# A change to a kernel

A Trainium2 kernel in raw Bass. Each change is traced through the code before it is run; then its result is given, and at the end why.

## The inputs

From the reference program:

~~~python
D_MODEL = 1024
BATCH = 1
SEQ = 256
DEPTH = 2
DEC_BATCH = 8
DEC_SEQ = 4
PAST_LEN = 256
PAGE_SIZE = 128
HEAD_DIM = 64
H_A = 8
H_B = 8
KV_B = 2
G_B = H_B // KV_B
H_IDX = 8
D_IDX = 64
MOBA_BLOCK = 256
MOBA_TOPK = 3
DSA_TOPK = 256
NUM_BUCKETS = 32
MAX_DISTANCE = 128
D_CONV = D_MODEL
CONV_W = 3
N_GROUPS = 4
EXPERTS_PER_GROUP = 8
N_EXPERTS = N_GROUPS * EXPERTS_PER_GROUP
EXPERT_TOPK = 2
D_EXPERT = D_MODEL // 2
EXPERT_ROWS = 128
MOBA_Q_CHUNK = 32
DSA_Q_CHUNK = 128
LN_EPS = 1e-5
N_ATTN_LAYERS = (DEPTH + 1) // 2
N_CONV_LAYERS = DEPTH // 2
ATTN_COLS = (H_A * HEAD_DIM, H_A * HEAD_DIM, H_A * HEAD_DIM,
             H_B * HEAD_DIM, KV_B * HEAD_DIM, KV_B * HEAD_DIM,
             H_IDX * D_IDX, D_IDX, H_IDX)
ATTN_SPLITS = tuple(int(s) for s in np.cumsum(ATTN_COLS)[:-1])
ATTN_IN = sum(ATTN_COLS)
ATTN_OUT = (H_A + H_B) * HEAD_DIM
kernel_name = 'hybrid_moba_dsa_shortconv_hmoe_step'
F32 = jnp.float32
~~~

The reference program's inputs, by name, type and shape:

~~~text
x_prompt: float32 [1, 256, 1024]
x_sample: float32 [8, 4, 1024]
cache_k_a: float32 [1, 20, 128, 8, 64]
cache_v_a: float32 [1, 20, 128, 8, 64]
cache_k_b: float32 [1, 20, 128, 2, 64]
cache_v_b: float32 [1, 20, 128, 2, 64]
cache_k_idx: float32 [1, 20, 128, 64]
state_conv: float32 [1, 8, 2, 1024]
page_table: int32 [8, 2]
rel_bias: float32 [32, 16]
w_attn_in: float32 [1, 1024, 2888]
w_attn_out: float32 [1, 1024, 1024]
w_conv_in: float32 [1, 1024, 3072]
conv_w: float32 [1, 3, 1024]
w_conv_out: float32 [1, 1024, 1024]
w_router_group: float32 [2, 1024, 4]
b_router_group: float32 [2, 4]
w_router_expert: float32 [2, 1024, 32]
b_router_expert: float32 [2, 32]
w_exp_gate: float32 [2, 32, 1024, 512]
w_exp_up: float32 [2, 32, 1024, 512]
w_exp_down: float32 [2, 32, 512, 1024]
ln_g: float32 [2, 2, 1024]
ln_b: float32 [2, 2, 1024]
~~~

## The kernel

This version passes the check below. Parts that the changes do not touch are left out, as marked.

~~~python
import math
from contextlib import ExitStack
import numpy as np
import concourse.bass as bass
from concourse import mybir
F32 = mybir.dt.float32
I32 = mybir.dt.int32
U32 = mybir.dt.uint32
ALU = mybir.AluOpType
ACT = mybir.ActivationFunctionType
AX = mybir.AxisListType
D = 1024
DC = D // 128
SEQ = 256
DEC_B, DEC_T = 8, 4
NS = DEC_B * DEC_T
NTOK = SEQ + NS
TILES = [(0, 128), (128, 128), (256, NS)]
DEPTH = 2
ALPHA = (2 * DEPTH) ** 0.25
EPS = 1e-5
PAST, PAGE = 256, 128
N_PAGES = PAST // PAGE
NK_S = PAST + DEC_T
HD, HA, HB, KVB, HI = 64, 8, 8, 2, 8
HEADS = HA + HB
# ... lines 27 to 32 left out
QK_SCALE = 1.0 / math.sqrt(HD)
NEG, TAKEN = -1e30, -3e38
ATTN_IN = 2888
NE, NG, EPG, FE = 32, 4, 8, 512
FC = FE // 128
CAP = 64
PASSES = -(-NTOK // CAP)
SLOTS = PASSES * NE * CAP
DIST0 = PAST + DEC_T - 1
TABLE_W = 388
# ... lines 43 to 63 left out
        tok = (4 * g + b) * DEC_T + q
# ... lines 65 to 85 left out
def build_in(nc, t, ctx, stage):
    def sem(name):
        return ctx.enter_context(nc.semaphore(name))
    TOTAL = 53200
    mem = ctx.enter_context(nc.sbuf_tensor("mem", [128, TOTAL], F32))
    def region(lo, hi):
        at = [lo]
        def take(*dims):
            n = int(np.prod(dims))
            a = mem[:, at[0]:at[0] + n]
            at[0] += n + n % 2
            assert at[0] <= hi, (lo, hi, at[0])
            names = "abcd"[:len(dims)]
            if len(dims) > 1:
                sizes = {x: d for x, d in zip(names[:-1], dims)}
                a = a.rearrange("p (" + " ".join(names) + ") -> p " + " ".join(names), **sizes)
            return a
        return take
    SLOT = 3 * DC * FE
    S0 = TOTAL - 3 * SLOT
    WORK = 9350
    common = region(0, WORK)
    CST = common(C_STAY)
    X = common(3, D)
    XT = common(DC, NTOK)
# ... lines 111 to 121 stand in the diff
    slots = [mem[:, S0 + k * SLOT:S0 + (k + 1) * SLOT] for k in range(3)]
    WG = [s[:, 0:4096].rearrange("p (c f) -> p c f", c=DC) for s in slots]
    WU = [s[:, 4096:8192].rearrange("p (c f) -> p c f", c=DC) for s in slots]
    WD = [s[:, 8192:12288].rearrange("p (c n) -> p c n", c=FC) for s in slots]
    slot0 = region(S0, S0 + SLOT)
# ... lines 127 to 141 stand in the diff
    MX, SUM, RIN = work(32), work(32), work(32)
    SMX, SSUM, SRIN, MX8, WVT, WV, WM, PGT, PN = work(4), work(4), work(4), work(8), work(8), work(2), work(2, 32), work(16), work(4, 32)
# ... lines 144 to 152 stand in the diff
    ZT, UB, HSB, CB, SCW, SCT, UL = cv(DC, NTOK), cv(2, SEQ + 2 + DEC_B * 6), cv(2, NTOK), cv(2, NTOK), cv(D), cv(DC, 19), cv(DC, 18)
    bank = [ctx.enter_context(nc.psum_tensor(f"bank{i}", [128, 512], F32)) for i in range(8)]
    table_d = nc.dram_tensor("bias_table", [128, 17, TABLE_W], F32).ap()
    xrows_d = [nc.dram_tensor(f"x_rows{i}", [NTOK, D], F32).ap() for i in range(DEPTH)]
    slot_tok_d = [nc.dram_tensor(f"slot_token{i}", [SLOTS, 1], I32).ap() for i in range(DEPTH)]
    yslot_d = [nc.dram_tensor(f"slot_out{i}", [NE * CAP, D], F32).ap() for i in range(DEPTH)]
    ymore_d = [nc.dram_tensor(f"slot_more{i}", [SLOTS - NE * CAP, D], F32).ap() for i in range(DEPTH)]
    ld_const, ld_x, ld_small, ld_rb, ld_ln, ld_pt, ld_wout = (sem("ld_" + n) for n in ("const", "x", "small", "rb", "ln", "pt", "wout"))
    ld_win = [sem(f"ld_win{k}") for k in range(3)]
    st_rows, st_out, st_state, st_tab, ld_bias, ld_state, ld_wco = (sem(n) for n in ("st_rows", "st_out", "st_state", "st_tab", "ld_bias", "ld_state", "ld_wco"))
    act_own, dve_own, pool_own = sem("act_own"), sem("dve_own"), sem("pool_own")
    rb_zero, rb_set, tab_psum, tab_sb = (sem(n) for n in ("rb_zero", "rb_set", "tab_psum", "tab_sb"))
    xT_psum, xT_evac, proj_psum, proj_evac = (sem(n) for n in ("xT_psum", "xT_evac", "proj_psum", "proj_evac"))
    ktok_psum, ktok_evac = sem("ktok_psum"), sem("ktok_evac")
    idx_psum, idx_relu, idx_acc, sel_ready, comb_ready = (sem(n) for n in ("idx_psum", "idx_relu", "idx_acc", "sel_ready", "comb_ready"))
# ... lines 168 to 174 stand in the diff
    smp_scored, smp_exp, smp_p, smp_T, smp_Tevac, smp_O, smp_y = (
        sem("smp_" + n) for n in ("scored", "exp", "p", "T", "Tevac", "O", "y"))
    op_psum, op_added, ln_stat, ln_rstd, ln_done = (sem(n) for n in ("op_psum", "op_added", "ln_stat", "ln_rstd", "ln_done"))
    ro_psum, ro_top, ro_exp, ro_hot, ro_rank, ro_slot = (sem("ro_" + n) for n in ("psum", "top", "exp", "hot", "rank", "slot"))
    st_x, zero_set, st_zero, scattered, ld_tok, tok_f, tok_T, tok_idx = (
        sem(n) for n in ("st_x", "zero_set", "st_zero", "scattered", "ld_tok", "tok_f", "tok_T", "tok_idx"))
# ... lines 181 to 196 stand in the diff
            n[0] += 1
            ins.then_inc(own, 1)
            eng.wait_ge(own, n[0])
        return link
    def wait(eng, s, value):
        if isinstance(value, int) and value <= 0:
            return
# ... lines 204 to 213 stand in the diff
    block = ctx.enter_context(nc.Block())
    @block.sync
    def _(sp):
# ... lines 217 to 221 left out
        for k, (lo, n) in enumerate(W_BLOCKS):
# ... lines 223 to 243 left out
        k_caches = [(t["cache_k_a"].rearrange(pages), 0, 512), (t["cache_k_b"].rearrange(pages), 512, 128),
                    (t["cache_k_idx"].rearrange("l p t d -> (l p) t d"), 640, 64)]
# ... lines 246 to 263 stand in the diff
            sp.dma_start(WU[k], t["w_exp_up"][layer, e].rearrange("(p c) f -> p c f", c=DC)).then_inc(ld_wu[k], 16)
            if free is not None:
                wait(sp, dn_psum, free)
            sp.dma_start(WD[k], t["w_exp_down"][layer, e].rearrange("(c p) n -> p c n", p=128)).then_inc(ld_wd[k], 16)
        def experts(layer):
            base = NE * layer
            sp.wait_ge(ln_done, 6 * layer + 3)
# ... lines 271 to 276 stand in the diff
                for u in range(6):
                    load_expert(layer, i, u, base + number(i, u) - 2)
            for u in range(NE % 6):
# ... lines 280 to 287 stand in the diff
                        sp.dma_start(WG[0], t["w_exp_gate"][layer, e].rearrange("(p c) f -> p c f", c=DC)).then_inc(s["w"], 16)
                        sp.dma_start(WU[0], t["w_exp_up"][layer, e].rearrange("(p c) f -> p c f", c=DC)).then_inc(s["w"], 16)
                        sp.dma_start(WD[0], t["w_exp_down"][layer, e].rearrange("(c p) n -> p c n", p=128)).then_inc(s["w"], 16)
                sp.wait_ge(s["dn"], n_more)
# ... lines 292 to 320 stand in the diff
        sp.dma_start(t["y_sample"].rearrange("b t d -> (b t) d"), X[0:NS, 2, :]).then_inc(st_out, 16)
        sp.wait_ge(st_out, 32)
# ... lines 323 to 329 stand in the diff
            pool.dma_start(slot_tok_d[layer].rearrange("(p n) o -> p (n o)", p=128), ZERO.bitcast(I32)).then_inc(st_zero, 16)
        pool.wait_ge(proj_evac, len(PROJ))
        for u in range(2 * HB):
            h, qt = HA + u // 2, u % 2
            n = 128 * (qt + 1)
# ... lines 335 to 342 stand in the diff
            wait(pool, smp_S, b - 1)
            nc.gpsimd.tensor_copy(KTB[b % 2][:, 0:4, PAST:NK_S], QKVT[:, KA:KA + 4, lo:lo + DEC_T])
# ... lines 345 to 353 left out
        def experts(layer):
# ... lines 355 to 360 left out
            for i, (_, n) in enumerate(TILES):
                for k in range(2):
                    pool.indirect_dma_start(
# ... lines 364 to 391 stand in the diff
                        n = (r - 1) * NE + e
                        pool.wait_ge(s["T"], n)
                        pool.dma_start(IDXC[0:CAP, 0:1].bitcast(I32), slot_tok_d[layer][bass.ds((r * NE + e) * CAP, CAP)]).then_inc(s["tok"], 16)
                        pool.wait_ge(s["tok"], 16 * (n + 1))
# ... lines 396 to 402 stand in the diff
            for k in range(2):
                pool.wait_ge(st_y[k], 16 * (NE // 2) * (layer + 1))
# ... lines 405 to 431 left out
    def _(act):
        link = linker(act, act_own)
        def copy(out, in_):
            return nc.scalar.copy(out, in_)
        def silu(out, in_):
            return nc.scalar.activation(out, in_, ACT.Silu)
# ... lines 438 to 440 left out
        for i in range(DEPTH):
            act.dma_start(WR[:, i, :, 0:NG], t["w_router_group"][i].rearrange("(c p) n -> p c n", p=128)).then_inc(ld_small, 16)
# ... lines 443 to 468 stand in the diff
                rows = TILES[tile][1]
                copy(V[0:rows, tile, col:col + n], src[0:rows, 0:n]).then_inc(proj_evac, 1)
# ... lines 471 to 479 left out
        for i in range(2 * HI):
# ... lines 481 to 483 left out
            nc.scalar.activation(RELU[:, i % 2, 0:n], bank[i % 2][:, 0:n], ACT.Relu).then_inc(idx_relu, 1)
# ... lines 485 to 500 stand in the diff
                copy(YT[:, u // 4, 0:SEQ], bank[4 + (u // 4) % 2][:, 0:SEQ]).then_inc(att_Oevac, 1)
# ... lines 502 to 535 left out
        def experts(layer):
            base = NE * layer
            for i in range(3):
                act.wait_ge(ro_top, 2 * (3 * layer + i) + 1)
                nc.scalar.activation(L8[0:TILES[i][1], 0:NG], L8[0:TILES[i][1], 0:NG], ACT.Exp, bias=GT[0:TILES[i][1], 0:1],
                                     accum_out=GSUM[0:TILES[i][1], i:i + 1]).then_inc(ro_exp, 1)
# ... lines 542 to 573 stand in the diff
                act.wait_ge(st_y[k], 16 * (NE // 2) * (layer + 1))
            with act.If(full > 0):
                with act.Fori(1, PASSES) as r:
# ... lines 577 to 591 stand in the diff
        evac_xT(1)
# ... lines 593 to 611 left out
    def _(dve):
        link = linker(dve, dve_own)
        V_ = nc.vector
# ... lines 615 to 638 left out
        for qt in range(2):
# ... lines 640 to 644 left out
        def score(u):
# ... lines 646 to 669 stand in the diff
        V_.memset(QAS, 0.0)
# ... lines 671 to 732 left out
        def route(layer):
# ... lines 734 to 776 left out
            link(V_.tensor_reduce(GT[0:1, 3:4], bank[7][0:1, 96:128], AX.X, ALU.max))
# ... lines 778 to 794 stand in the diff
                for u in range(6):
# ... lines 796 to 800 left out
            with dve.If(full > 0):
                with dve.Fori(1, PASSES) as r:
# ... lines 803 to 810 stand in the diff
            for i, (_, n) in enumerate(TILES):
                x, y0, y1 = X[0:n, i, :], YG[0:n, 0, :], YG[0:n, 1, :]
                done = 6 * layer + 2 * i
# ... lines 814 to 855 left out
    @block.tensor
# ... lines 857 to 863 stand in the diff
        def transpose_x(k):
# ... lines 865 to 873 left out
        for g, (load, lo, n, chunk, tile, _) in enumerate(PROJ):
# ... lines 875 to 906 left out
        def scores(u):
            h, qt = u // 2, u % 2
            n, p = 128 * (qt + 1), 64 * (h % 2)
            if h < HA:
                q, k = QA + h // 2, KA + h // 2
# ... lines 912 to 925 stand in the diff
            pe.wait_ge(att_Tevac, u + 1)
# ... lines 927 to 929 left out
            out = bank[4 + (h // 2) % 2][64 * (h % 2):64 * (h % 2) + 64, 128 * qt:128 * qt + 128]
# ... lines 931 to 940 stand in the diff
        values(2 * HEADS - 1)
# ... lines 942 to 980 left out
        for j in range(4):
# ... lines 982 to 984 left out
            tr(bank[j][0:NS, 256:384], PN[:, j, :], 128).then_inc(smp_T, 1)
# ... lines 986 to 996 stand in the diff
                for odd in range(2):
# ... lines 998 to 1004 stand in the diff
            last.then_inc(smp_O, 1)
# ... lines 1006 to 1014 left out
        def route(layer):
# ... lines 1016 to 1028 left out
                mm(bank[7][0:n, 32 * i:32 * i + 32], TRI[0:n, 0:n], HOT[0:n, i, :], start=i == 0, stop=True).then_inc(ro_rank, 1)
            for i, (_, n) in enumerate(TILES):
# ... lines 1031 to 1084 stand in the diff
            with pe.If(full > 0):
                with pe.Fori(1, PASSES) as r:
                    with pe.Fori(0, NE) as e:
# ... lines 1088 to 1100 stand in the diff
        pe.wait_ge(smp_y, 1)
# ... lines 1102 to 1161 left out
~~~

## The check

Each version is built for the chip and then run in the instruction-level simulator with its race detector on. The run must end, and the outputs must be finite and agree with the reference within bounds. A version can fail by a data race, a semaphore race, a deadlock, NaN or inf, wrong values, a read of memory that it has not written, or a refusal by the build. The simulator fills memory that was never written with NaN and refuses most reads of bytes that still belong to an earlier tile.

## Change 1, to the kernel above

~~~diff
--- before.py
+++ after.py
@@ -111,11 +111,11 @@
     LNP = common(2, D)
     WR = common(DEPTH, DC, NG + NE)
     RBI = common(DEPTH, NG + NE)
-    SLOTI, SLOTM, TOKI, IDXI, IDXC, FLAG = common(6), common(6), common(3), common(NE), common(2), common(2)
+    SLOTI, SLOTM, TOKI, IDXI, IDXC, FLAG = common(6), common(6), common(3), common(NE // 2), common(4), common(2)
     ZERO = common(SLOTS // 128)
     NEGH, L8, GT, GATE, EF, RK, QQ, SLOTF = common(1), common(8), common(6), common(6), common(6), common(6), common(6), common(6)
     TOP8, GIX, EIX, GSUM, RR, DEN = common(8), common(8), common(8), common(3), common(3), common(3)
-    HOT, HOTK, LG, PEN, RANKT, TKI, TKF = common(3, NE), common(6, NE), common(NG + NE), common(NG), common(NE), common(CAP), common(CAP)
+    HOT, HOTK, LG, PEN, RANKT, TKI, TKF = common(3, NE), common(6, NE), common(NG + NE), common(NG), common(NE), common(2 * CAP), common(2 * CAP)
     STATS, MV, VE, RSTD = common(12), common(3, 2), common(3), common(3)
     ID, TRI, ONE = CST[:, C_ID:C_ID + 128], CST[:, C_TRI:C_TRI + 128], CST[:, C_ONE:C_ONE + 128]
     IOTA = CST[:, C_IOTA:C_IOTA + NE]
@@ -127,15 +127,19 @@
     WOUT, V, KTOK = slot0(DC, D), slot0(3, 648), slot0(3, 704)
     att = region(S0 + SLOT, TOTAL)
     WIN = [att(DC, 512) for _ in range(3)]
-    QKVT, YT, BM = att(19, NTOK), att(DC, NTOK), att(17, 256)
+    att_rest = region(S0 + 2 * SLOT, TOTAL)
+    QKVT, BM = att_rest(19, NTOK), att_rest(17, 256)
+    PB, COMB = att_rest(5, 256), att_rest(4, 256)
+    YT = XT
     sample = region(S0 + SLOT, S0 + SLOT + 3 * 4096)
     KRAW = [sample(N_PAGES, 704) for _ in range(2)]
+    VRAW = [None, None, *(a[:, :, 0:640] for a in KRAW)]
     KTB = [sample(6, NK_S) for _ in range(2)]
-    VRAW = [sample(N_PAGES, 640) for _ in range(2)]
+    VRAW[0:2] = [sample(N_PAGES, 640) for _ in range(2)]
     QAS, QBS, QIS, PT = sample(4, DEC_B, 32), sample(DEC_B, 32), sample(DEC_B, 32), sample(4, 3, 128)
     RIS = [sample(NK_S) for _ in range(2)]
     work = region(WORK, S0)
-    PB, PTB, COMB, SELM, ACC, RELU = work(3, 256), work(2, 2, 128), work(2, 256), work(2, 256), work(2, 256), work(2, 256)
+    PTB, SELM, ACC, RELU = work(2, 2, 128), work(2, 256), work(2, 256), work(2, 256)
     SBIAS, SMASK, PS4, SCS = work(2, NK_S), work(NK_S), work(4, NK_S), work(NK_S + PADS_S)
     AC = work(C_END - C_STAY)
     TAB, RB = work(TABLE_W), work(17)
@@ -144,9 +148,11 @@
     REP, PAT, HM, NEW, OH = (AC[:, a - C_STAY:b - C_STAY] for a, b in (
         (C_REP, C_PAT), (C_PAT, C_HM), (C_HM, C_NEW), (C_NEW, C_OH), (C_OH, C_END)))
     moe = region(WORK, S0)
-    XG, XGT, SG, HT, YO = moe(2, D), moe(2, DC, CAP), moe(2, FC, CAP), moe(2, FC, CAP), moe(2, D)
+    XG, HID, HT, YO = moe(3, D), moe(2, FE), moe(2, FC, CAP), moe(2, D // 2)
+    XT2 = XT.rearrange("p c n -> p (c n)")
+    XGT = [a.rearrange("p (c n) -> p c n", c=DC) for a in (XT2[:, 0:DC * 2 * CAP], XT2[:, DC * 2 * CAP:2 * DC * 2 * CAP], moe(DC * 2 * CAP))]
     YG = region(WORK, S0)(2, D)
-    WC = [slots[1 + k // 3][:, 4096 * (k % 3):4096 * (k % 3 + 1)].rearrange("p (c n) -> p c n", c=DC) for k in range(6)]
+    WC = [slots[2 * (k // 3)][:, 4096 * (k % 3):4096 * (k % 3 + 1)].rearrange("p (c n) -> p c n", c=DC) for k in range(6)]
     WCO = region(S0 + SLOT, TOTAL)(DC, D)
     ULT = region(S0 + SLOT + 8192, TOTAL)(D)
     cv = region(WORK, S0)
@@ -168,7 +174,7 @@
     att_S, att_scored, att_exp, att_p, att_T, att_Tevac, att_O, att_Oevac = (
         sem("att_" + n) for n in ("S", "scored", "exp", "p", "T", "Tevac", "O", "Oevac"))
     ld_k = [sem(f"ld_k{k}") for k in range(2)]
-    ld_v = [sem(f"ld_v{k}") for k in range(2)]
+    ld_v = [sem(f"ld_v{k}") for k in range(4)]
     kt_psum, kt_evac, k_new, q_zero, q_cut, smp_S, smp_Sevac, smp_relu = (
         sem(n) for n in ("kt_psum", "kt_evac", "k_new", "q_zero", "q_cut", "smp_S", "smp_Sevac", "smp_relu"))
     w_psum, w_mat, sc_psum, sc_mask, rep_psum = (sem(n) for n in ("w_psum", "w_mat", "sc_psum", "sc_mask", "rep_psum"))
@@ -181,16 +187,16 @@
     ld_wg = [sem(f"ld_wg{k}") for k in range(3)]
     ld_wu = [sem(f"ld_wu{k}") for k in range(3)]
     ld_wd = [sem(f"ld_wd{k}") for k in range(3)]
-    gath = [sem(f"gath{k}") for k in range(2)]
-    idx_cur, xg_T, xg_evac, gu_psum, silu_done, h_done, dn_psum, y_evac = (
-        sem(n) for n in ("idx_cur", "xg_T", "xg_evac", "gu_psum", "silu_done", "h_done", "dn_psum", "y_evac"))
+    gath = [sem(f"gath{k}") for k in range(3)]
+    idx_cur, xg_zero, xg_T, xg_evac, gu_psum, silu_done, h_done, ht_T, ht_evac, dn_psum, y_evac = (
+        sem(n) for n in ("idx_cur", "xg_zero", "xg_T", "xg_evac", "gu_psum", "silu_done", "h_done", "ht_T", "ht_evac", "dn_psum", "y_evac"))
     st_y = [sem(f"st_y{k}") for k in range(2)]
     ygath = [sem(f"ygath{k}") for k in range(2)]
     y_used, pe_passed, pool_passed = sem("y_used"), sem("pe_passed"), sem("pool_passed")
     ld_wc = [sem(f"ld_wc{k}") for k in range(2)]
     cv_in_T, cv_in, cv_psum, cv_h, cv_u, cv_z, cv_lT, cv_lsb = (
         sem("cv_" + n) for n in ("in_T", "in", "psum", "h", "u", "z", "lT", "lsb"))
-    more = [{n: sem(f"more{i}_{n}") for n in ("w", "tok", "gath", "T", "Tevac", "gu", "silu", "h", "dn", "y", "st", "more")} for i in range(DEPTH)]
+    more = [{n: sem(f"more{i}_{n}") for n in ("w", "tok", "gath", "T", "Tevac", "gu", "silu", "h", "hT", "hTe", "dn", "y", "st", "more")} for i in range(DEPTH)]
     def linker(eng, own):
         n = [0]
         def link(ins):
@@ -204,10 +210,19 @@
         eng.wait_ge(s, value)
     def number(i, u):
         return 6 * i + u
+    ORDER = [(2, 1, 0), (0, 2, 1)]
+    def slot_of(layer, u):
+        return ORDER[layer][u % 3]
     def slot_loads(layer, i, u):
-        return 16 * (layer * (-(-(NE - u % 3) // 3)) + 2 * i + u // 3 + 1)
-    def pair_count(layer, i, u):
+        before = sum(1 for e in range(layer * NE) if slot_of(0, e) == slot_of(layer, u))
+        return 16 * (before + 2 * i + u // 3 + 1)
+    def store_count(layer, i, u):
         return 16 * (layer * (NE // 2) + 3 * i + u // 2 + 1)
+    def gather_count(layer, i, v):
+        before = layer * sum(1 for q in range(NE // 2) if q % 3 == v % 3)
+        return 16 * (before + i + 1)
+    AHEAD, NP, NSB = 3, 5, 4
+    S_BANKS = (0, 1, 6, 7)
     tiled = "(t p) n -> p t n"
     flat = "l b t h d -> (l b t) (h d)"
     n_more = (PASSES - 1) * NE
@@ -246,18 +261,23 @@
         v_caches = [(t["cache_v_a"].rearrange(pages), 0, 512), (t["cache_v_b"].rearrange(pages), 512, 128)]
         n_phys = k_caches[0][0].shape[0]
         sp.wait_ge(ld_pt, 16)
-        for caches, buf, ld, used, per in ((k_caches, KRAW, ld_k, kt_psum, 3), (v_caches, VRAW, ld_v, smp_O, 1)):
+        for caches, buf, ld in ((k_caches, KRAW, ld_k), (v_caches, VRAW, ld_v)):
             for b in range(DEC_B):
-                wait(sp, used, per * (b - 1))
+                if caches is k_caches:
+                    wait(sp, kt_psum, 3 * (b - 1))
+                elif b in (2, 3):
+                    sp.wait_ge(kt_psum, 3 * (DEC_B - 3 + b))
+                else:
+                    wait(sp, smp_O, b - 3)
                 for pg in range(N_PAGES):
                     page = sp.value_load(PGT[0:1, b * N_PAGES + pg:b * N_PAGES + pg + 1].bitcast(I32), min_val=0, max_val=n_phys - 1)
                     for cache, lo, n in caches:
-                        sp.dma_start(buf[b % 2][:, pg, lo:lo + n], cache[page]).then_inc(ld[b % 2], 16)
+                        sp.dma_start(buf[b % len(buf)][:, pg, lo:lo + n], cache[page]).then_inc(ld[b % len(buf)], 16)
         sp.wait_ge(st_rows, 160)
         if stage < 6:
             return
         def load_expert(layer, i, u, free=None):
-            e, k = number(i, u), u % 3
+            e, k = number(i, u), slot_of(layer, u)
             if free is not None:
                 wait(sp, gu_psum, free)
             sp.dma_start(WG[k], t["w_exp_gate"][layer, e].rearrange("(p c) f -> p c f", c=DC)).then_inc(ld_wg[k], 16)
@@ -271,6 +291,8 @@
             sp.dma_start(xrows_d[layer][0:SEQ].rearrange(tiled, p=128), X[:, 0:2, :]).then_inc(st_x, 16)
             sp.dma_start(xrows_d[layer][SEQ:NTOK], X[0:NS, 2, :]).then_inc(st_x, 16)
             load_ln(2 * layer + 1)
+            sp.wait_ge(gath[1], gather_count(layer, 0, 1))
+            load_expert(layer, 0, 2)
             for u in (3, 4, 5):
                 load_expert(layer, 0, u, base + u - 2)
             with sp.Fori(1, NE // 6) as i:
@@ -280,8 +302,8 @@
                 load_expert(layer, NE // 6, u, base + number(NE // 6, u) - 2)
             s = more[layer]
             full = sp.value_load(FLAG[0:1, layer:layer + 1].bitcast(I32), min_val=0, max_val=1)
-            sp.wait_ge(dn_psum, base + NE)
             with sp.If(full > 0):
+                sp.wait_ge(dn_psum, base + NE)
                 with sp.Fori(1, PASSES) as r:
                     with sp.Fori(0, NE) as e:
                         sp.wait_ge(s["dn"], (r - 1) * NE + e)
@@ -292,29 +314,37 @@
                 sp.wait_ge(s["st"], 16 * n_more)
             with sp.Else():
                 sp.nop()
+        sp.wait_ge(smp_Tevac, 4)
+        load_expert(0, 0, 0)
+        sp.wait_ge(smp_y, 1)
+        load_expert(0, 0, 1)
         sp.wait_ge(op_psum, 3)
-        for u in range(3):
-            load_expert(0, 0, u)
         experts(0)
         if stage < 8:
             return
-        load_expert(1, 0, 0)
         w_cv = t["w_conv_in"][0].rearrange("(c p) n -> p c n", p=128)
-        for k in range(6):
-            half, part = k // 3, k % 3
-            lo = part * D + half * 512
-            sp.dma_start(WC[k], w_cv[:, :, lo:lo + 512]).then_inc(ld_wc[half], 16)
+        def load_conv(half):
+            for part in range(3):
+                lo = part * D + half * 512
+                sp.dma_start(WC[3 * half + part], w_cv[:, :, lo:lo + 512]).then_inc(ld_wc[half], 16)
+        sp.wait_ge(gu_psum, NE - 2)
+        sp.wait_ge(dn_psum, NE - 2)
+        load_conv(0)
+        for k in range(2):
+            sp.wait_ge(ygath[k], 48)
+        load_conv(1)
         sp.wait_ge(ln_done, 6)
         load_ln(2)
+        sp.dma_start(WCO, t["w_conv_out"][0].rearrange("(c p) n -> p c n", p=128)).then_inc(ld_wco, 16)
         sp.wait_ge(cv_psum, 12)
-        sp.dma_start(WCO, t["w_conv_out"][0].rearrange("(c p) n -> p c n", p=128)).then_inc(ld_wco, 16)
+        load_expert(1, 0, 0)
+        sp.wait_ge(cv_psum, 24)
+        load_expert(1, 0, 1)
         sp.wait_ge(cv_lsb, 1)
         sp.dma_start(t["new_conv_prompt"].rearrange("l b t d -> (l b t) d"), ULT[0:2, :]).then_inc(st_state, 16)
         sp.dma_start(t["new_conv_sample"].rearrange("l b t d -> (l b t) d"), ULT[2:18, :]).then_inc(st_state, 16)
         sp.wait_ge(st_state, 32)
         sp.wait_ge(op_psum, 6)
-        for u in (1, 2):
-            load_expert(1, 0, u)
         experts(1)
         sp.wait_ge(ln_done, 12)
         sp.dma_start(t["y_prompt"][0].rearrange("(t p) d -> p t d", p=128), X[:, 0:2, :]).then_inc(st_out, 16)
@@ -323,7 +353,7 @@
     @block.gpsimd
     def _(pool):
         link = linker(pool, pool_own)
-        nc.gpsimd.memset(ZERO.bitcast(I32), 0).then_inc(zero_set, 1)
+        nc.gpsimd.memset(ZERO.bitcast(I32), NTOK).then_inc(zero_set, 1)
         nc.gpsimd.memset(NEGH, -0.5).then_inc(zero_set, 1)
         pool.wait_ge(zero_set, 2)
         for layer in range(DEPTH):
@@ -335,8 +365,8 @@
             if u == 0:
                 pool.wait_ge(ld_bias, 16 * 10)
                 pool.wait_ge(sel_ready, 2)
-            wait(pool, att_scored, 2 * HA + u - 1)
-            nc.gpsimd.tensor_tensor(COMB[:, u % 2, 0:n], BM[:, h, 256 - n:256] if qt == 0 else BM[:, h, 0:n],
+            wait(pool, att_scored, 2 * HA + u - 3)
+            nc.gpsimd.tensor_tensor(COMB[:, u % 4, 0:n], BM[:, h, 256 - n:256] if qt == 0 else BM[:, h, 0:n],
                                     SELM[:, qt, 0:n], ALU.add).then_inc(comb_ready, 1)
         for b in range(DEC_B):
             lo = SEQ + DEC_T * b
@@ -364,28 +394,30 @@
                         out=slot_tok_d[layer], out_offset=bass.IndirectOffsetOnAxis(ap=SLOTI[0:n, 2 * i + k:2 * i + k + 1].bitcast(I32), axis=0),
                         in_=TOKI[0:n, i:i + 1].bitcast(I32), in_offset=None).then_inc(scattered, 16)
             pool.wait_ge(scattered, 96 * (layer + 1))
-            pool.dma_start(TKI[0:NE, :].bitcast(I32), slot_tok_d[layer][0:NE * CAP].rearrange("(e j) o -> e (j o)", e=NE)).then_inc(ld_tok, 16)
+            pool.dma_start(TKI[0:NE // 2, :].bitcast(I32), slot_tok_d[layer][0:NE * CAP].rearrange("(e j) o -> e (j o)", e=NE // 2)).then_inc(ld_tok, 16)
+            nc.gpsimd.memset(XG, 0.0).then_inc(xg_zero, 1)
             pool.wait_ge(tok_idx, layer + 1)
             pool.wait_ge(st_x, 32 * (layer + 1))
-            def gather(i, u, free):
-                e, k = number(i, u), u % 2
-                wait(pool, xg_T, free)
-                nc.gpsimd.tensor_copy(IDXC[0:CAP, k:k + 1].bitcast(I32), IDXI[0:CAP, bass.ds(e, 1)].bitcast(I32)).then_inc(idx_cur, 1)
-                pool.wait_ge(idx_cur, base + e + 1)
+            pool.wait_ge(xg_zero, layer + 1)
+            def gather(i, v):
+                q = 3 * i + v
+                wait(pool, xg_T, base // 2 + q - 2)
+                nc.gpsimd.tensor_copy(IDXC[0:2 * CAP, v:v + 1].bitcast(I32), IDXI[0:2 * CAP, bass.ds(q, 1)].bitcast(I32)).then_inc(idx_cur, 1)
+                pool.wait_ge(idx_cur, base // 2 + q + 1)
                 pool.sem_inc(pool_passed, 1)
                 pool.indirect_dma_start(
-                    out=XG[0:CAP, k, :], out_offset=None, in_=xrows_d[layer],
-                    in_offset=bass.IndirectOffsetOnAxis(ap=IDXC[0:CAP, k:k + 1].bitcast(I32), axis=0)).then_inc(gath[k], 16)
-            for u in range(6):
-                gather(0, u, base + u - 1)
+                    out=XG[0:2 * CAP, v, :], out_offset=None, in_=xrows_d[layer],
+                    in_offset=bass.IndirectOffsetOnAxis(ap=IDXC[0:2 * CAP, v:v + 1].bitcast(I32), axis=0),
+                    bounds_check=NTOK - 1, oob_is_err=False).then_inc(gath[v], 16)
+            for v in range(3):
+                gather(0, v)
             with pool.Fori(1, NE // 6) as i:
-                for u in range(6):
-                    gather(i, u, base + number(i, u) - 1)
-            for u in range(NE % 6):
-                gather(NE // 6, u, base + number(NE // 6, u) - 1)
+                for v in range(3):
+                    gather(i, v)
+            gather(NE // 6, 0)
             s = more[layer]
             full = pool.value_load(FLAG[0:1, layer:layer + 1].bitcast(I32), min_val=0, max_val=1)
-            pool.wait_ge(xg_T, base + NE)
+            pool.wait_ge(xg_T, (base + NE) // 2)
             with pool.If(full > 0):
                 with pool.Fori(1, PASSES) as r:
                     with pool.Fori(0, NE) as e:
@@ -396,7 +428,8 @@
                         pool.sem_inc(pool_passed, 1)
                         pool.indirect_dma_start(
                             out=XG[0:CAP, 0, :], out_offset=None, in_=xrows_d[layer],
-                            in_offset=bass.IndirectOffsetOnAxis(ap=IDXC[0:CAP, 0:1].bitcast(I32), axis=0)).then_inc(s["gath"], 16)
+                            in_offset=bass.IndirectOffsetOnAxis(ap=IDXC[0:CAP, 0:1].bitcast(I32), axis=0),
+                            bounds_check=NTOK - 1, oob_is_err=False).then_inc(s["gath"], 16)
                 pool.wait_ge(s["st"], 16 * n_more)
             with pool.Else():
                 pool.nop()
@@ -443,26 +476,29 @@
             act.dma_start(WR[:, i, :, NG:NG + NE], t["w_router_expert"][i].rearrange("(c p) n -> p c n", p=128)).then_inc(ld_small, 16)
             act.dma_start(RBI[:, i, 0:NG], t["b_router_group"][i].partition_broadcast(128)).then_inc(ld_small, 16)
             act.dma_start(RBI[:, i, NG:NG + NE], t["b_router_expert"][i].partition_broadcast(128)).then_inc(ld_small, 16)
+        def load_biases():
+            act.wait_ge(st_tab, 16)
+            def skew(offset, dims):
+                return bass.AP(tensor=table_d.tensor, offset=offset, ap=dims)
+            pitch = 17 * TABLE_W
+            act.dma_start(BM, skew(DIST0 - 128, [[pitch - 1, 128], [TABLE_W, 17], [1, 256]])).then_inc(ld_bias, 16)
+            for q in range(4):
+                for g in range(2):
+                    act.dma_start(SBIAS[32 * q:32 * q + 32, g, :],
+                                  skew(DIST0 - PAST + 8 * g * TABLE_W, [[TABLE_W, 8], [pitch - 1, 4], [1, NK_S]])).then_inc(ld_bias, 16)
+            act.dma_start(SMASK[0:NS, :], skew(DIST0 - PAST + 16 * TABLE_W, [[4 * pitch, 8], [pitch - 1, 4], [1, NK_S]])).then_inc(ld_bias, 16)
+        def evac_xT(k):
+            for c in range(DC):
+                act.wait_ge(xT_psum, DC * k + c + 1)
+                copy(XT[:, c, :], bank[c % 4][:, 0:NTOK]).then_inc(xT_evac, 1)
         act.wait_ge(tab_psum, 1)
         copy(TAB[0:17, :], bank[7][0:17, 0:TABLE_W]).then_inc(tab_sb, 1)
         act.wait_ge(tab_sb, 1)
         act.dma_start(table_d.rearrange("p h n -> h p n"), TAB[0:17, :].unsqueeze(1).to_broadcast([17, 128, TABLE_W])).then_inc(st_tab, 16)
-        act.wait_ge(st_tab, 16)
-        def skew(offset, dims):
-            return bass.AP(tensor=table_d.tensor, offset=offset, ap=dims)
-        pitch = 17 * TABLE_W
-        act.dma_start(BM, skew(DIST0 - 128, [[pitch - 1, 128], [TABLE_W, 17], [1, 256]])).then_inc(ld_bias, 16)
-        for q in range(4):
-            for g in range(2):
-                act.dma_start(SBIAS[32 * q:32 * q + 32, g, :],
-                              skew(DIST0 - PAST + 8 * g * TABLE_W, [[TABLE_W, 8], [pitch - 1, 4], [1, NK_S]])).then_inc(ld_bias, 16)
-        act.dma_start(SMASK[0:NS, :], skew(DIST0 - PAST + 16 * TABLE_W, [[4 * pitch, 8], [pitch - 1, 4], [1, NK_S]])).then_inc(ld_bias, 16)
-        def evac_xT(k):
-            for c in range(DC):
-                act.wait_ge(xT_psum, DC * k + c + 1)
-                copy(XT[:, c, :], bank[c % 4][:, 0:NTOK]).then_inc(xT_evac, 1)
         evac_xT(0)
         for g, (_, _, n, chunk, tile, col) in enumerate(PROJ):
+            if g == 12:
+                load_biases()
             act.wait_ge(proj_psum, g + 1)
             src = bank[4 + g % 4]
             if chunk is None:
@@ -485,16 +521,17 @@
         def exps(u):
             n = 128 * (u % 2 + 1)
             act.wait_ge(att_scored, u + 1)
-            nc.scalar.activation(PB[:, u % 3, 0:n], PB[:, u % 3, 0:n], ACT.Exp, bias=MX[:, u:u + 1],
+            nc.scalar.activation(PB[:, u % NP, 0:n], PB[:, u % NP, 0:n], ACT.Exp, bias=MX[:, u:u + 1], scale=-1.0,
                                  accum_out=SUM[:, u:u + 1]).then_inc(att_exp, 1)
         def evac_T(u):
             act.wait_ge(att_T, u + 1)
             wait(act, att_O, u - 1)
             copy(PTB[:, u % 2, 0:u % 2 + 1, :], bank[2 + u % 2][:, 0:128 * (u % 2 + 1)].rearrange("p (a b) -> p a b", b=128)).then_inc(att_Tevac, 1)
-        exps(0)
+        for u in range(AHEAD):
+            exps(u)
         for u in range(2 * HEADS):
-            if u + 1 < 2 * HEADS:
-                exps(u + 1)
+            if u + AHEAD < 2 * HEADS:
+                exps(u + AHEAD)
             evac_T(u)
             if u % 4 == 3:
                 act.wait_ge(att_O, u + 1)
@@ -542,32 +579,42 @@
                 act.wait_ge(ro_top, 2 * (3 * layer + i) + 2)
                 nc.scalar.activation(RR[0:TILES[i][1], i:i + 1], TOP8[0:TILES[i][1], 1:2], ACT.Exp,
                                      bias=GT[0:TILES[i][1], 1:2]).then_inc(ro_exp, 1)
-            def gathered(i, u, last=False):
+            def store(row0, table, y, done):
+                return act.dma_start(table[bass.ds(row0, CAP)].rearrange("j (h n) -> h j n", h=2),
+                                     y).then_inc(done, 16)
+            def gathered(i, v):
+                Q = base // 2 + 3 * i + v
+                act.wait_ge(xg_T, Q + 1)
+                wait(act, gu_psum, 2 * Q - 4)
+                for half in range(2):
+                    last = copy(XGT[v][:, 4 * half:4 * half + 4, :],
+                                bank[half][:, 0:8 * CAP].rearrange("p (c n) -> p c n", c=4))
+                last.then_inc(xg_evac, 1)
+            def output(i, u):
                 E, k = base + number(i, u), u % 2
-                act.wait_ge(xg_T, E + 1)
-                wait(act, gu_psum, E - 1)
-                copy(XGT[:, k, :, :], bank[k][:, 0:DC * CAP].rearrange("p (c n) -> p c n", c=DC)).then_inc(xg_evac, 1)
-            def rest(i, u, nxt):
+                act.wait_ge(dn_psum, E + 1)
+                wait(act, st_y[k], store_count(layer, i, u) - 16)
+                copy(YO[0:2 * CAP, k, :], bank[6 + k][0:2 * CAP, :]).then_inc(y_evac, 1)
+                act.wait_ge(y_evac, E + 1)
+                store(number(i, u) * CAP, yslot_d[layer], YO[0:2 * CAP, k, :], st_y[k])
+            def step(i, u, before, nxt):
                 E, k = base + number(i, u), u % 2
                 act.wait_ge(gu_psum, E + 1)
-                wait(act, h_done, E - 1)
-                silu(SG[:, k, :, :], bank[2 + k][:, 0:FC * CAP].rearrange("p (f n) -> p f n", f=FC)).then_inc(silu_done, 1)
+                wait(act, ht_T, E - 1)
+                silu(HID[CAP:2 * CAP, k, :], bank[2 + k][0:CAP, :]).then_inc(silu_done, 1)
+                if before is not None:
+                    output(*before)
                 if nxt is not None:
                     gathered(*nxt)
-                act.wait_ge(dn_psum, E + 1)
-                wait(act, st_y[k], pair_count(layer, i, u) - 16)
-                copy(YO[0:CAP, k, 0:512], bank[4 + 2 * k][0:CAP, :])
-                copy(YO[0:CAP, k, 512:D], bank[5 + 2 * k][0:CAP, :]).then_inc(y_evac, 1)
-                act.wait_ge(y_evac, E + 1)
-                act.dma_start(yslot_d[layer][bass.ds(number(i, u) * CAP, CAP)], YO[0:CAP, k, :]).then_inc(st_y[k], 16)
             gathered(0, 0)
             for u in range(6):
-                rest(0, u, (0, u + 1) if u < 5 else (1, 0))
+                step(0, u, (0, u - 1) if u else None, (0, u // 2 + 1) if u in (0, 2) else (1, 0) if u == 4 else None)
             with act.Fori(1, NE // 6) as i:
                 for u in range(6):
-                    rest(i, u, (i, u + 1) if u < 5 else (i + 1, 0))
+                    step(i, u, (i, u - 1) if u else (i - 1, 5), (i, u // 2 + 1) if u in (0, 2) else (i + 1, 0) if u == 4 else None)
             for u in range(NE % 6):
-                rest(NE // 6, u, (NE // 6, u + 1) if u + 1 < NE % 6 else None)
+                step(NE // 6, u, (NE // 6, u - 1) if u else (NE // 6 - 1, 5), None)
+            output(NE // 6, NE % 6 - 1)
             s = more[layer]
             full = act.value_load(FLAG[0:1, layer:layer + 1].bitcast(I32), min_val=0, max_val=1)
             for k in range(2):
@@ -577,15 +624,14 @@
                     with act.Fori(0, NE) as e:
                         n = (r - 1) * NE + e
                         act.wait_ge(s["T"], n + 1)
-                        copy(XGT[:, 0, :, :], bank[0][:, 0:DC * CAP].rearrange("p (c n) -> p c n", c=DC)).then_inc(s["Tevac"], 1)
+                        copy(XGT[0][:, :, 0:CAP], bank[0][:, 0:DC * CAP].rearrange("p (c n) -> p c n", c=DC)).then_inc(s["Tevac"], 1)
                         act.wait_ge(s["gu"], n + 1)
-                        silu(SG[:, 0, :, :], bank[2][:, 0:FC * CAP].rearrange("p (f n) -> p f n", f=FC)).then_inc(s["silu"], 1)
+                        silu(HID[CAP:2 * CAP, 0, :], bank[2][0:CAP, :]).then_inc(s["silu"], 1)
                         act.wait_ge(s["dn"], n + 1)
                         act.wait_ge(s["st"], 16 * n)
-                        copy(YO[0:CAP, 0, 0:512], bank[4][0:CAP, :])
-                        copy(YO[0:CAP, 0, 512:D], bank[5][0:CAP, :]).then_inc(s["y"], 1)
+                        copy(YO[0:2 * CAP, 0, :], bank[6][0:2 * CAP, :]).then_inc(s["y"], 1)
                         act.wait_ge(s["y"], n + 1)
-                        act.dma_start(ymore_d[layer][bass.ds(n * CAP, CAP)], YO[0:CAP, 0, :]).then_inc(s["st"], 16)
+                        store(n * CAP, ymore_d[layer], YO[0:2 * CAP, 0, :], s["st"])
                 act.wait_ge(s["st"], 16 * n_more)
             with act.Else():
                 act.nop()
@@ -646,24 +692,24 @@
             h, qt = u // 2, u % 2
             n = 128 * (qt + 1)
             dve.wait_ge(att_S, u + 1)
-            wait(dve, att_T, u - 2)
+            wait(dve, att_T, u - NP + 1)
             if h < HA:
                 bias = BM[:, h, 128:256] if qt == 0 else BM[:, h, :]
             else:
                 dve.wait_ge(comb_ready, u - 2 * HA + 1)
-                bias = COMB[:, u % 2, 0:n]
-            link(V_.tensor_tensor_reduce(PB[:, u % 3, 0:n], bank[u % 2][:, 0:n], bias, QK_SCALE, -3e38,
-                                         ALU.add, ALU.max, MX[:, u:u + 1]))
-            V_.tensor_scalar(MX[:, u:u + 1], MX[:, u:u + 1], -1.0, None, ALU.mult).then_inc(att_scored, 1)
+                bias = COMB[:, u % 4, 0:n]
+            V_.tensor_tensor_reduce(PB[:, u % NP, 0:n], bank[S_BANKS[u % NSB]][:, 0:n], bias, -QK_SCALE, 3e38,
+                                    ALU.add, ALU.min, MX[:, u:u + 1]).then_inc(att_scored, 1)
         def norm(u):
             n = 128 * (u % 2 + 1)
             dve.wait_ge(att_exp, u + 1)
             link(V_.reciprocal(RIN[:, u:u + 1], SUM[:, u:u + 1]))
-            V_.tensor_scalar(PB[:, u % 3, 0:n], PB[:, u % 3, 0:n], RIN[:, u:u + 1], None, ALU.mult).then_inc(att_p, 1)
-        score(0)
+            V_.tensor_scalar(PB[:, u % NP, 0:n], PB[:, u % NP, 0:n], RIN[:, u:u + 1], None, ALU.mult).then_inc(att_p, 1)
+        for u in range(AHEAD):
+            score(u)
         for u in range(2 * HEADS):
-            if u + 1 < 2 * HEADS:
-                score(u + 1)
+            if u + AHEAD < 2 * HEADS:
+                score(u + AHEAD)
             norm(u)
         if stage < 4:
             return
@@ -778,17 +824,19 @@
             link(V_.tensor_scalar(GT[0:1, 4:5], GT[0:1, 3:4], float(CAP), None, ALU.is_gt))
             V_.tensor_copy(FLAG[0:1, layer:layer + 1].bitcast(I32), GT[0:1, 4:5]).then_inc(ro_slot, 1)
             dve.wait_ge(ld_tok, 16 * (layer + 1))
-            V_.tensor_copy(TKF[0:NE, :], TKI[0:NE, :].bitcast(I32)).then_inc(tok_f, 1)
+            V_.tensor_copy(TKF[0:NE // 2, :], TKI[0:NE // 2, :].bitcast(I32)).then_inc(tok_f, 1)
             dve.wait_ge(tok_T, layer + 1)
-            V_.tensor_copy(IDXI[0:CAP, :].bitcast(I32), bank[6][0:CAP, 0:NE]).then_inc(tok_idx, 1)
+            V_.tensor_copy(IDXI[0:2 * CAP, :].bitcast(I32), bank[6][0:2 * CAP, 0:NE // 2]).then_inc(tok_idx, 1)
         def experts(layer):
             base = NE * layer
             def hidden(i, u):
                 E, k = base + number(i, u), u % 2
                 dve.wait_ge(silu_done, E + 1)
+                h = HID[CAP:2 * CAP, k, :]
+                V_.tensor_tensor(h, h, bank[2 + k][CAP:2 * CAP, :], ALU.mult).then_inc(h_done, 1)
+                dve.wait_ge(ht_T, E + 1)
                 wait(dve, dn_psum, E - 1)
-                V_.tensor_tensor(HT[:, k, :, :], SG[:, k, :, :],
-                                 bank[2 + k][:, FC * CAP:2 * FC * CAP].rearrange("p (f n) -> p f n", f=FC), ALU.mult).then_inc(h_done, 1)
+                V_.tensor_copy(HT[:, k, :, :], bank[4 + k][:, 0:FC * CAP].rearrange("p (f n) -> p f n", f=FC)).then_inc(ht_evac, 1)
             for u in range(6):
                 hidden(0, u)
             with dve.Fori(1, NE // 6) as i:
@@ -803,8 +851,9 @@
                     with dve.Fori(0, NE) as e:
                         n = (r - 1) * NE + e
                         dve.wait_ge(s["silu"], n + 1)
-                        V_.tensor_tensor(HT[:, 0, :, :], SG[:, 0, :, :],
-                                         bank[2][:, FC * CAP:2 * FC * CAP].rearrange("p (f n) -> p f n", f=FC), ALU.mult).then_inc(s["h"], 1)
+                        V_.tensor_tensor(HID[CAP:2 * CAP, 0, :], HID[CAP:2 * CAP, 0, :], bank[2][CAP:2 * CAP, :], ALU.mult).then_inc(s["h"], 1)
+                        dve.wait_ge(s["hT"], n + 1)
+                        V_.tensor_copy(HT[:, 0, :, :], bank[4][:, 0:FC * CAP].rearrange("p (f n) -> p f n", f=FC)).then_inc(s["hTe"], 1)
                 dve.wait_ge(s["st"], 16 * n_more)
             with dve.Else():
                 dve.nop()
@@ -857,7 +906,7 @@
     def _(pe):
         mm = nc.tensor.matmul
         def tr(out, in_, n):
-            return nc.tensor.transpose(out, in_, ID[0:n, 0:n])
+            return nc.tensor.transpose(out, in_, ID[0:n, 0:n] if n is not None else ID[CAP:2 * CAP, CAP:2 * CAP])
         pe.wait_ge(ld_const, 32)
         pe.wait_ge(ld_rb, 16)
         mm(bank[7][0:17, 0:TABLE_W], RB[0:33, :], OH[0:33, :], start=True, stop=True).then_inc(tab_psum, 1)
@@ -912,14 +961,14 @@
             else:
                 b = h - HA
                 q, k = QB + b // 2, KB if b % 2 == b // (HB // KVB) else KBS
-            wait(pe, att_scored, u - 1)
-            mm(bank[u % 2][:, 0:n], QKVT[p:p + 64, q, 128 * qt:128 * qt + 128], QKVT[p:p + 64, k, 0:n],
+            wait(pe, att_scored, u - NSB + 1)
+            mm(bank[S_BANKS[u % NSB]][:, 0:n], QKVT[p:p + 64, q, 128 * qt:128 * qt + 128], QKVT[p:p + 64, k, 0:n],
                start=True, stop=True).then_inc(att_S, 1)
         def transpose_p(u):
             pe.wait_ge(att_p, u + 1)
             wait(pe, att_Tevac, u - 1)
             for kt in range(u % 2 + 1):
-                last = tr(bank[2 + u % 2][:, 128 * kt:128 * kt + 128], PB[:, u % 3, 128 * kt:128 * kt + 128], 128)
+                last = tr(bank[2 + u % 2][:, 128 * kt:128 * kt + 128], PB[:, u % NP, 128 * kt:128 * kt + 128], 128)
             last.then_inc(att_T, 1)
         def values(u):
             h, qt = u // 2, u % 2
@@ -931,10 +980,11 @@
             for kt in range(qt + 1):
                 last = mm(out, V[:, kt, col:col + 64], PTB[:, u % 2, kt, :], start=kt == 0, stop=kt == qt)
             last.then_inc(att_O, 1)
-        scores(0)
+        for u in range(AHEAD):
+            scores(u)
         for u in range(2 * HEADS):
-            if u + 1 < 2 * HEADS:
-                scores(u + 1)
+            if u + AHEAD < 2 * HEADS:
+                scores(u + AHEAD)
             transpose_p(u)
             if u >= 1:
                 values(u - 1)
@@ -986,11 +1036,11 @@
         pe.wait_ge(smp_Tevac, 4)
         for b in range(DEC_B):
             g, r0 = b // 4, 32 * (b % 4)
-            pe.wait_ge(ld_v[b % 2], 16 * 4 * (b // 2 + 1))
+            pe.wait_ge(ld_v[b % 4], 16 * 4 * (b // 4 + 1))
             for c in range(4):
                 out = bank[4][:, 32 * b + 8 * c:32 * b + 8 * c + 8]
                 for kt in range(3):
-                    v = VRAW[b % 2][:, kt, 128 * c:128 * c + 128] if kt < 2 else V[0:NS, 2, 128 * c:128 * c + 128]
+                    v = VRAW[b % 4][:, kt, 128 * c:128 * c + 128] if kt < 2 else V[0:NS, 2, 128 * c:128 * c + 128]
                     p = PT[:, g, kt, r0 + 8 * c:r0 + 8 * c + 8] if kt < 2 else PT[0:NS, g, 2, r0 + 8 * c:r0 + 8 * c + 8]
                     mm(out, v, p, start=kt == 0, stop=kt == 2)
             for kv in range(2):
@@ -998,7 +1048,7 @@
                     out = bank[5][64 * odd:64 * odd + 64, 16 * b + 8 * kv:16 * b + 8 * kv + 8].rearrange("p (i q) -> p i q", i=2)
                     for kt in range(3):
                         k_rows = 128 if kt < 2 else NS
-                        v = (VRAW[b % 2][:, kt, 512 + 64 * kv:576 + 64 * kv] if kt < 2
+                        v = (VRAW[b % 4][:, kt, 512 + 64 * kv:576 + 64 * kv] if kt < 2
                              else V[0:NS, 2, 512 + 64 * kv:576 + 64 * kv])
                         p = PT[0:k_rows, 2 + g, kt, r0 + 16 * kv:r0 + 16 * kv + 16].rearrange("p (i o q) -> p i o q", i=2, o=2)[:, :, odd, :]
                         last = mm(out, v, p, start=kt == 0, stop=kt == 2)
@@ -1031,54 +1081,68 @@
                 last = mm(bank[7][0:1, 96:128], ONE[0:n, 0:1], HOT[0:n, i, :], start=i == 0, stop=i == 2)
             last.then_inc(ro_rank, 1)
             pe.wait_ge(tok_f, layer + 1)
-            tr(bank[6][0:CAP, 0:NE], TKF[0:NE, :], NE).then_inc(tok_T, 1)
+            tr(bank[6][0:2 * CAP, 0:NE // 2], TKF[0:NE // 2, :], NE // 2).then_inc(tok_T, 1)
             pe.wait_ge(tok_idx, layer + 1)
         def experts(layer):
             base = NE * layer
-            def transpose_rows(x, out):
+            def transpose_rows(x, n, outs):
+                per = DC // len(outs)
                 for c in range(DC):
-                    last = tr(out[:, CAP * c:CAP * c + CAP], x.rearrange("n (p c) -> n p c", c=DC)[:, :, c], CAP)
+                    last = tr(outs[c // per][:, n * (c % per):n * (c % per) + n], x.rearrange("n (p c) -> n p c", c=DC)[:, :, c], n)
                 return last
             def gate_up(x, wg, wu, out, up_ready=None):
-                for part, w in ((0, wg), (1, wu)):
-                    if part == 1 and up_ready is not None:
+                for c in range(DC):
+                    mm(out[0:CAP, :], x[:, c, :], wg[:, c, :], start=c == 0, stop=c == DC - 1)
+                    if c == 0 and up_ready is not None:
                         pe.wait_ge(*up_ready)
-                    for f in range(FC):
-                        for c in range(DC):
-                            lo = CAP * (FC * part + f)
-                            last = mm(out[:, lo:lo + CAP], w[:, c, 128 * f:128 * f + 128], x[:, c, :], start=c == 0, stop=c == DC - 1)
+                    last = mm(out[CAP:2 * CAP, :], x[:, c, :], wu[:, c, :], start=c == 0, stop=c == DC - 1)
                 return last
-            def down(h, wd, outs):
-                for half in range(2):
-                    for f in range(FC):
-                        last = mm(outs[half][0:CAP, :], h[:, f, :], wd[:, f, 512 * half:512 * half + 512], start=f == 0, stop=f == FC - 1)
+            def transpose_h(h, out):
+                for f in range(FC):
+                    last = tr(out[:, CAP * f:CAP * f + CAP], h[:, 128 * f:128 * f + 128], None)
                 return last
-            def gathered(i, u):
-                E, k = base + number(i, u), u % 2
-                pe.wait_ge(gath[k], pair_count(layer, i, u))
-                wait(pe, xg_evac, E - 1)
+            def down(h, wd, out):
+                for f in range(FC):
+                    for half in range(2):
+                        last = mm(out[CAP * half:CAP * half + CAP, :], h[:, f, :], wd[:, f, 512 * half:512 * half + 512],
+                                  start=f == 0, stop=f == FC - 1)
+                return last
+            def gathered(i, v):
+                Q = base // 2 + 3 * i + v
+                pe.wait_ge(gath[v], gather_count(layer, i, v))
+                wait(pe, xg_evac, Q)
                 pe.sem_inc(pe_passed, 1)
-                transpose_rows(XG[0:CAP, k, :], bank[k]).then_inc(xg_T, 1)
-            def rest(i, u, nxt):
-                E, k, s = base + number(i, u), u % 2, u % 3
-                pe.wait_ge(xg_evac, E + 1)
+                transpose_rows(XG[0:2 * CAP, v, :], 2 * CAP, (bank[0], bank[1])).then_inc(xg_T, 1)
+            def output(i, u):
+                E, k, s = base + number(i, u), u % 2, slot_of(layer, u)
+                pe.wait_ge(ht_evac, E + 1)
+                wait(pe, y_evac, E - 1)
+                pe.wait_ge(ld_wd[s], slot_loads(layer, i, u))
+                down(HT[:, k, :, :], WD[s], bank[6 + k]).then_inc(dn_psum, 1)
+            def step(i, u, before, nxt):
+                E, k, s, v = base + number(i, u), u % 2, slot_of(layer, u), u // 2
+                pe.wait_ge(xg_evac, base // 2 + 3 * i + v + 1)
                 wait(pe, h_done, E - 1)
                 pe.wait_ge(ld_wg[s], slot_loads(layer, i, u))
-                gate_up(XGT[:, k, :, :], WG[s], WU[s], bank[2 + k], (ld_wu[s], slot_loads(layer, i, u))).then_inc(gu_psum, 1)
+                gate_up(XGT[v][:, :, CAP * k:CAP * k + CAP], WG[s], WU[s], bank[2 + k],
+                        (ld_wu[s], slot_loads(layer, i, u))).then_inc(gu_psum, 1)
+                if before is not None:
+                    output(*before)
+                pe.wait_ge(h_done, E + 1)
+                wait(pe, ht_evac, E - 1)
+                pe.sem_inc(pe_passed, 1)
+                transpose_h(HID[CAP:2 * CAP, k, :], bank[4 + k]).then_inc(ht_T, 1)
                 if nxt is not None:
                     gathered(*nxt)
-                pe.wait_ge(h_done, E + 1)
-                wait(pe, y_evac, E - 1)
-                pe.wait_ge(ld_wd[s], slot_loads(layer, i, u))
-                down(HT[:, k, :, :], WD[s], (bank[4 + 2 * k], bank[5 + 2 * k])).then_inc(dn_psum, 1)
             gathered(0, 0)
             for u in range(6):
-                rest(0, u, (0, u + 1) if u < 5 else (1, 0))
+                step(0, u, (0, u - 1) if u else None, (0, u // 2 + 1) if u in (0, 2) else (1, 0) if u == 4 else None)
             with pe.Fori(1, NE // 6) as i:
                 for u in range(6):
-                    rest(i, u, (i, u + 1) if u < 5 else (i + 1, 0))
+                    step(i, u, (i, u - 1) if u else (i - 1, 5), (i, u // 2 + 1) if u in (0, 2) else (i + 1, 0) if u == 4 else None)
             for u in range(NE % 6):
-                rest(NE // 6, u, (NE // 6, u + 1) if u + 1 < NE % 6 else None)
+                step(NE // 6, u, (NE // 6, u - 1) if u else (NE // 6 - 1, 5), None)
+            output(NE // 6, NE % 6 - 1)
             s = more[layer]
             full = pe.value_load(FLAG[0:1, layer:layer + 1].bitcast(I32), min_val=0, max_val=1)
             pe.wait_ge(y_evac, base + NE)
@@ -1088,13 +1152,16 @@
                         n = (r - 1) * NE + e
                         pe.wait_ge(s["gath"], 16 * (n + 1))
                         pe.sem_inc(pe_passed, 1)
-                        transpose_rows(XG[0:CAP, 0, :], bank[0]).then_inc(s["T"], 1)
+                        transpose_rows(XG[0:CAP, 0, :], CAP, (bank[0],)).then_inc(s["T"], 1)
                         pe.wait_ge(s["Tevac"], n + 1)
                         pe.wait_ge(s["w"], 48 * (n + 1))
-                        gate_up(XGT[:, 0, :, :], WG[0], WU[0], bank[2]).then_inc(s["gu"], 1)
+                        gate_up(XGT[0][:, :, 0:CAP], WG[0], WU[0], bank[2]).then_inc(s["gu"], 1)
                         pe.wait_ge(s["h"], n + 1)
+                        pe.sem_inc(pe_passed, 1)
+                        transpose_h(HID[CAP:2 * CAP, 0, :], bank[4]).then_inc(s["hT"], 1)
+                        pe.wait_ge(s["hTe"], n + 1)
                         pe.wait_ge(s["y"], n)
-                        down(HT[:, 0, :, :], WD[0], (bank[4], bank[5])).then_inc(s["dn"], 1)
+                        down(HT[:, 0, :, :], WD[0], bank[6]).then_inc(s["dn"], 1)
                 pe.wait_ge(s["st"], 16 * n_more)
             with pe.Else():
                 pe.nop()
~~~

### Trace

1. Inventory, in diff order.
 - Common region: IDXI 32→16, IDXC 2→4, TKI and TKF 64→128.
 - Layout: QKVT, BM, PB(5) and COMB(4) in slot 2. YT aliases XT. VRAW has four buffers, two of them over KRAW. HID is new; XG(3), HT, YO and XGT[0..2] are resized or moved; XGT[0] and XGT[1] sit in XT. WC moves to slots 0 and 2.
 - Semaphores: ld_v 4, gath 3, xg_zero, ht_T, ht_evac, more hT/hTe. Helpers slot_of, slot_loads, store_count, gather_count.
 - SP: V loads, expert and conv prefetches moved.
 - Pool: ZERO filled with 288, COMB depth 4, pair gathers with a bounds check.
 - ACT: biases loaded at g==12, exps with scale -1, gathered/output/step.
 - DVE: negated score, hidden in two parts.
 - PE: four score banks, two-half gate_up and down, transpose_h.

2. Space. SLOT = 12288 and S0 = 53200-36864 = 16336. att_rest: 5472+4352+1280+1024 = 12128 of 12288 floats, 640 B free. sample: 2816+3120+2560+1024+256+256+1536+520 = 12088 of 12288, 800 B free. moe: 3072+1024+512+1024+1024 = 6656 of 6986, 1320 B free. XT holds 2304 and two XGT take 2048. Common without CST: 3072+2304+2048+576+72+38+80+46+36+616+26 = 8914, which leaves 436 floats for C_STAY. ID, TRI, ONE and IOTA take 416. C_STAY is left out, so this fits unless more than 20 further columns stay. Growth is 114 floats.

3. YT over XT: does a projection still read XT? YT is written by `copy(YT[:, u // 4, 0:SEQ], ...)` after att_O. PE issued the projections earlier, and the Trainium skill's tensor engine page says matmuls complete in program order. Closed.

4. V buffers. b=2 waits kt_psum 3*(8-3+2)=21, so KRAW[0]'s last user b=6 is transposed. b=3 waits 24, for b=7. b=4 waits smp_O 1, for b=0. Four DMAs per b give `16 * 4 * (b // 4 + 1)`: 64, then 128. Exact.

5. Attention depth. PE scores(u) waits att_scored u-3, so u-4 left its bank. PB slot u%5 waits att_T u-4, so u-5 is transposed. COMB waits att_scored 16+u-3, so u-4 is read. Can it lock? At u=0 PE has issued scores 0..2, then scores(3) with no wait. DVE score(3) has no att_T wait, then norm(0) feeds transpose_p(0). Middle u=10: DVE score(13) needs att_T 9, i.e. transpose 8, already behind norm(8). Last: u+3 stops at 31. No cycle. Banks 6 and 7 are new for scores; earlier projection data there is covered by proj_evac only if PE waits on it in lines left out. PE's index work reads QKVT, written by those copies, so such a wait has to exist for most of them.

6. Negated score: `-QK_SCALE, 3e38, ALU.add, ALU.min`, then Exp with scale -1 and bias MX. Does the bias keep its sign? If the scale multiplies the sum (s+bias), PB = -QK(s+bias), MX = -max, and Exp gets QK(s+bias)-max: identical to before. If the scale multiplied only s, the bias sign would flip. The Trainium skill does not say which, and the table build is left out. The first reading makes the edit a plain algebraic one that also drops a DVE instruction. This stays a residual doubt, not a fault.

7. Slot use, layer 0: u=0→2, 1→1, 2→0. Slot 2 loads after smp_Tevac 4: QKVT, BM, PB and COMB have been consumed by engines feeding that chain. Slot 1 loads after smp_y 1: sample values are done. Slot 0 (WOUT, V) loads after op_psum 3. Layer 1: slot 0 after cv_psum 12, slot 2 after 24, slot 1 after op_psum 6 and st_state 32. Layer 0 loads per slot are 11 (slot 2), 11 (slot 1) and 10 (slot 0), so slot_loads for layer 1 u=0 starts at 16*11, matching `before`.

8. Conv prefetch. The last user of slot 0 is expert 29: gu_psum and dn_psum 30 cover it. Slot 2's is 30 and slot 1's is 31: ygath 48 comes after every output store. The overflow pass into slot 0 is drained on SP by `s["st"]` first. Clean.

9. Tokens. TKI is [16,128]; its transpose puts pair q in column q, rows 0..63 for expert 2q. Empty slots hold 288, `bounds_check=NTOK - 1` skips them, and XG would be unwritten there: NaN? `memset(XG, 0.0)` with `pool.wait_ge(xg_zero, layer + 1)` precedes every gather. Later trips keep finite old rows whose outputs no token selects.

10. Gathers. q=0..14 in five trips, then q=15 with v=0. Wait xg_T base/2+q-2: q=3 needs 1, so pair 0 is transposed and both XG[0] and IDXC column 0 are free. gather_count v=0 in layer 1: before 6, first value 112; v=1: 5, 96. Right.

11. XGT. ACT waits gu_psum 2Q-4; Q=3 needs 2, both experts of pair 0. PE waits xg_evac Q before banks 0 and 1 again. The router's XT reads precede on PE.

12. Expert pipeline. Bank 2+k is rewritten after h_done E-1; HID[k] after ht_T E-1; bank 4+k after ht_evac E-1; HT[k] after dn_psum E-1; bank 6+k after y_evac E-1. Each names expert E-2 with counts one above its index. Deadlock at E=1: PE gate_up(1), output(0) needs ht_evac 1, which DVE gives after ht_T 1 from step 0. ACT silu(1), output(0), store. At u=4 the next pair is (i+1,0), last (5,0). The tail steps u=0,1 then output(5,1), E=31. Progress holds.

13. Interleaved start flags: gate_up writes partitions 0..63 and 64..127 of one bank. The skill's PSUM page clears bits per bank × quadrant, so the groups are independent; down likewise. transpose_h uses ID[64:128,64:128] with HID on partitions 64..127: a true identity block with matching rows. ACT moves partitions 0..63 to 64..127 in silu; starts 0 and 64 lie on quadrant bounds, and DVE then has all operands at 64.

14. Store: YO rows 0..63 hold columns 0..511 and rows 64..127 the rest, matching "h j n". The [2,64,512] against [128,512] pairing has the form already used for SBIAS. More pass: hT, hTe, s["y"] chain the reuses of HT and of banks 4 and 6.

15. Weighing: no printed line shows a certain fault. Residual doubts are the scale order in step 6, C_STAY in step 2, and banks 6 and 7 in step 5. The riskiest new access is the partially filled XG read, closed by the xg_zero wait. The forecast is a pass.

Verdict before the run: it passes the check (chance of passing: 77 in 100).

### Result

The version passed the check.

## Why change 1 passed

A near version failed with a data race:

~~~text
RaceCondition: Single-core race (core 0)
WRITE(mem) without proper synchronization with prior op WRITE(mem) that updates ld_wd2 to 176, but this WRITE only waited on ld_wd2 >= 160. Both are SDMA packets (numbered per (queue, engine) ring, over the whole run, in the order their producers registered them): prior is packets on HWDGE queue of SP (qSPDynamicHW) engines 0,1,2,3,4,5,6,7,8,9,10,11,12,13,14,15 (#200 on engine 0); current is packets on HWDGE queue of SP (qSPDynamicHW) engines 0,1,2,3,4,5,6,7,8,9,10,11,12,13,14,15 (#206 on engine 0): same ring (engine 0), but no packet from #200 up to (not including) #206 carries DMB or WB, and [cut]
[cut]
~~~

From that version to this one:

~~~diff
--- before.py
+++ after.py
@@ -153,5 +153,5 @@
     XGT = [a.rearrange("p (c n) -> p c n", c=DC) for a in (XT2[:, 0:DC * 2 * CAP], XT2[:, DC * 2 * CAP:2 * DC * 2 * CAP], moe(DC * 2 * CAP))]
     YG = region(WORK, S0)(2, D)
-    WC = [slots[2 - 2 * (k // 3)][:, 4096 * (k % 3):4096 * (k % 3 + 1)].rearrange("p (c n) -> p c n", c=DC) for k in range(6)]
+    WC = [slots[2 * (k // 3)][:, 4096 * (k % 3):4096 * (k % 3 + 1)].rearrange("p (c n) -> p c n", c=DC) for k in range(6)]
     WCO = region(S0 + SLOT, TOTAL)(DC, D)
     ULT = region(S0 + SLOT + 8192, TOTAL)(D)
@@ -211,5 +211,5 @@
     def number(i, u):
         return 6 * i + u
-    ORDER = [(2, 1, 0), (2, 0, 1)]
+    ORDER = [(2, 1, 0), (0, 2, 1)]
     def slot_of(layer, u):
         return ORDER[layer][u % 3]
~~~

The tightest place is the first conv prefetch. SP starts `load_conv(0)` after `sp.wait_ge(gu_psum, NE - 2)` and `sp.wait_ge(dn_psum, NE - 2)`. Both wait for 30, so experts 0 to 29 are finished and 30 and 31 may still run. In layer 0 `ORDER[0]` gives slot 2 the experts with u % 3 = 0, ending at expert 30, and slot 0 ends at expert 29. `slots[2 * (k // 3)]` puts the first conv half in slot 0, which is free. The second half takes slot 2 only after ygath 48 on both semaphores.

The near version had `slots[2 - 2 * (k // 3)]`, so the first half went to slot 2. Slot 2 receives 11 loads; the eleventh, expert 30, takes ld_wd2 to 176, while dn_psum 30 proves only expert 27's load, 160. Those are the message's two numbers. The current write is likely `WC[2]`, whose columns 4096 * 2 to 4096 * 3 are exactly `WD[2]`. Both writes sit on SP's queue, and the DMA page says a shared queue does not order writes.

`ORDER[1]` changes with it: expert 0 of layer 1 goes into the half freed at cv_psum 12, expert 1 into the one freed at 24. The rule comes from the code's counts; the message confirms it.

The trace in hindsight. The forecast was right. Step 8 decided it: it names expert 29 as slot 0's last user, 30 as slot 2's, and ties each to its wait. The near run fails on exactly that point, though step 15 ranked the XG read as the riskiest access instead. Recounted sums (12128, 12088, 6656, 8914), slot loads 11, 11 and 10, and gather counts 112 and 96 all hold. 

Step 2 rested on the left-out `C_STAY`, step 5 on left-out waits for banks 6 and 7, and step 6 on a guess about where the scale applies. The pass settles all three for the build and simulator; a chip run is not run.

To carry over. When a prefetch reuses a rotating weight slot before the loop has ended, work out which item used that slot last and check that the awaited count exceeds that item's index. Repeat this whenever the slot order or the target slot changes.
